# A change to a kernel

A Trainium2 kernel in Tile. Each change is traced through the code before it is run; then its result is given, and at the end why.

## The inputs

From the reference program:

~~~python
D_MODEL = 1024
BATCH = 1
SEQ = 512
DEPTH = 2
GRID_W = 64
CTX_LEN = 256
HEAD_DIM = 64
BRANCH_WIDTH = D_MODEL // 2
FOURIER_GROUP_DIM = 64
FOURIER_GROUPS = BRANCH_WIDTH // FOURIER_GROUP_DIM
CONV_WIDTH = BRANCH_WIDTH
CONV_KERNEL = 31
GQA_Q_HEADS = BRANCH_WIDTH // HEAD_DIM
GQA_GROUP = 4
GQA_KV_HEADS = GQA_Q_HEADS // GQA_GROUP
DIFF_QK_DIM = HEAD_DIM
DIFF_V_DIM = 2 * HEAD_DIM
DIFF_HEADS = BRANCH_WIDTH // DIFF_V_DIM
N_BRANCH = 4
FFN_HIDDEN = -(-8 * D_MODEL // (3 * 256)) * 256
ROPE_BASE = 10000.0
AXIS_ROT_DIM = HEAD_DIM // 2
Q_BLOCK = 128
EPS = 1e-6
LN_EPS = 1e-5
_IN_SIZES = (BRANCH_WIDTH,
             2 * CONV_WIDTH,
             GQA_Q_HEADS * HEAD_DIM,
             GQA_KV_HEADS * HEAD_DIM,
             GQA_KV_HEADS * HEAD_DIM,
             DIFF_HEADS * 2 * DIFF_QK_DIM,
             DIFF_HEADS * 2 * DIFF_QK_DIM,
             DIFF_HEADS * DIFF_V_DIM,
             N_BRANCH * D_MODEL)
IN_COLS = sum(_IN_SIZES)
~~~

The reference program's inputs, by name, type and shape:

~~~text
x: float32 [1, 512, 1024]
c: float32 [1, 1024]
ctx: float32 [1, 256, 1024]
c_ctx: float32 [1024]
w_ada: float32 [2, 1024, 6144]
b_ada: float32 [2, 6144]
norm_mix: float32 [2, 1024]
w_in: float32 [2, 1024, 7936]
w_four: float32 [2, 512, 1024]
conv_w: float32 [2, 31, 512]
conv_b: float32 [2, 512]
conv_ln_g: float32 [2, 512]
conv_ln_b: float32 [2, 512]
w_conv: float32 [2, 512, 1024]
q_norm: float32 [2, 64]
k_norm: float32 [2, 64]
w_gqa: float32 [2, 512, 1024]
lam_q1: float32 [2, 64]
lam_k1: float32 [2, 64]
lam_q2: float32 [2, 64]
lam_k2: float32 [2, 64]
diff_norm: float32 [2, 128]
w_diff: float32 [2, 512, 1024]
w_out: float32 [2, 1024, 1024]
norm_ffn: float32 [2, 1024]
w_ffn1: float32 [2, 1024, 2816]
w_ffn3: float32 [2, 1024, 2816]
w_ffn2: float32 [2, 2816, 1024]
final_norm: float32 [1024]
~~~

## The kernel

This version passes the check below. Parts that the changes do not touch are left out, as marked.

~~~python
import math
from contextlib import ExitStack
import numpy as np
import concourse.bass as bass
import concourse.tile as tile
from concourse import mybir
from concourse.masks import make_identity
from concourse._compat import with_exitstack
F32 = mybir.dt.float32
F32R = mybir.dt.float32r
AF = mybir.ActivationFunctionType
ALU = mybir.AluOpType
AX = mybir.AxisListType
PSUM = bass.MemoryType.PSUM
DRAM = bass.MemoryType.DRAM
P = 128
D = 1024
NC_ = D // P
X = 512
CT = 256
NTOK = X + CT
DEPTH = 2
FF = 2816
NF = FF // P
KT = 31
EPS = 1e-6
LN_EPS = 1e-5
UB = X + KT - 1 + CT + KT - 1
AB = UB - (KT - 1)
CO = X + KT - 1
OFF_F, OFF_C, OFF_GQ, OFF_GK, OFF_GV, OFF_DQ, OFF_DK, OFF_DV, OFF_G = (
    0, 512, 1536, 2048, 2176, 2304, 2816, 3328, 3840)
def segs(lo, hi):
    out = []
    if lo < X:
        out.append((lo, min(hi, X), 0))
    if hi > X:
        out.append((max(lo, X), hi, 1))
    return out
@with_exitstack
def block_kernel(ctx: ExitStack, tc: tile.TileContext, x, c, ctx_in, c_ctx, w_ada, b_ada, norm_mix, w_in,
# ... lines 42 to 44 left out
    nc = tc.nc
    cp = ctx.enter_context(tc.tile_pool(name="cp", bufs=1))
    hp = ctx.enter_context(tc.tile_pool(name="hp", bufs=1))
    accp = ctx.enter_context(tc.tile_pool(name="accp", bufs=8))
    wp = ctx.enter_context(tc.tile_pool(name="wp", bufs=4))
    tp = ctx.enter_context(tc.tile_pool(name="tp", bufs=3))
    smp = ctx.enter_context(tc.tile_pool(name="smp", bufs=6))
    dp = ctx.enter_context(tc.tile_pool(name="dp", bufs=1, space=DRAM))
    def ttile(n=512, name="t"):
        t = tp.tile([P, 512], F32, tag="t", name=name)
        return t[:, :n]
    ident = cp.tile([P, P], F32, name="ident")
    make_identity(nc, ident)
    ones2 = cp.tile([P, 2], F32, name="ones2")
    nc.vector.memset(ones2, 1.0)
    half2 = cp.tile([P, 2], F32, name="half2")
    nc.vector.memset(half2, 0.0)
    nc.vector.memset(half2[0:64, 0:1], 1.0)
    nc.vector.memset(half2[64:128, 1:2], 1.0)
    mean1 = cp.tile([P, 1], F32, name="mean1")
    nc.vector.memset(mean1, 1.0 / 512)
    mhalf = cp.tile([P, 16], F32, name="mhalf")
    nc.vector.memset(mhalf, -0.5)
    cosT = cp.tile([P, X], F32, name="cosT")
    sinT = cp.tile([P, X], F32, name="sinT")
    cols = cp.tile([P, 4, P], F32, name="cols")
    sil = cp.tile([P, NC_, 32], F32, name="sil")
    neglam = cp.tile([P, DEPTH], F32, name="neglam")
    xd = dp.tile([NC_, P, NTOK], F32, name="xd")
    C_BADA, C_NM, C_NF = 0, 96, 112
    mods = {}
    def col(g, i):
        return cols[:, g, i:i + 1]
    psx = ctx.enter_context(ExitStack())
    def ada_steps(l, b, ptile, wtile):
        pa = ptile()
        for k in range(NC_):
            for j in range(4):
                w = wtile()
                c0 = b * 2048 + j * 512
                nc.sync.dma_start(w, w_ada[l, k * P:(k + 1) * P, c0:c0 + 512])
                nc.tensor.matmul(pa[32 * j:32 * j + 32, :512], lhsT=sil[:, k, :], rhs=w,
                                 start=(k == 0), stop=(k == NC_ - 1), tile_position=(0, 32 * j))
            yield
        row = ttile(name="adarow")
        nc.vector.tensor_copy(row, pa[:, :512])
        pt = ptile()
        for q in range(4):
            nc.tensor.transpose(pt[:, q * P:(q + 1) * P], row[:, q * P:(q + 1) * P], ident)
        if b == 0:
            mods[l] = cp.tile([P, 48, 2], F32, tag=f"mod{l}", name=f"mod{l}")
        m = mods[l]
        src = pt[:, :512].rearrange("p (q j r) -> p j q r", q=4, j=4, r=32)[:, :, :, 0:2]
# ... lines 98 to 101 left out
        def fold(o, cn):
            for r in range(2):
                nc.vector.tensor_scalar(m[:, o:o + 8, r], m[:, o:o + 8, r], 1.0, None, op0=ALU.add)
                nc.vector.tensor_mul(m[:, o:o + 8, r], m[:, o:o + 8, r], cols[:, 0, cn + 8 * l:cn + 8 * l + 8])
# ... lines 106 to 113 left out
    with ExitStack() as st:
        ip = st.enter_context(tc.tile_pool(name="ip", bufs=1, reuse_waits="tile"))
        ps = st.enter_context(tc.tile_pool(name="ips", bufs=8, space=PSUM, reuse_waits="tile"))
        rows = [ip.tile([P, P], F32, name=f"rows{g}") for g in range(4)]
# ... lines 118 to 134 left out
        xrow = ip.tile([P, 6, D], F32, name="xrow")
        nc.scalar.dma_start(xrow[:, 0:4], x.rearrange("o (t p) d -> p (o t) d", p=P))
        nc.scalar.dma_start(xrow[:, 4:6], ctx_in.rearrange("o (t p) d -> p (o t) d", p=P))
        for g in (3, 0, 1, 2):
            pc = ps.tile([P, 512], F32, tag="T", name="pc")
# ... lines 140 to 142 left out
        th = smp.tile([P, 16], F32, tag="sil", name="th")
# ... lines 144 to 152 left out
        for cch in range(NC_):
            xc = accp.tile([P, NTOK], F32, tag="acc", name="xT")
            for lo, hi in ((0, 384), (384, 768)):
                pt = ps.tile([P, 512], F32, tag="T", name="ptx")
# ... lines 157 to 160 left out
        for _ in ada_steps(0, 0, lambda: ps.tile([P, 512], F32, tag="T", name="pa"), lambda: ip.tile([P, 512], F32, tag="wada", name="wada", bufs=16)):
# ... lines 162 to 164 left out
        lamv = ip.tile([P, 4, DEPTH, 64], F32, name="lamv")
        for i, v in enumerate((lam_q1, lam_k1, lam_q2, lam_k2)):
            nc.scalar.dma_start(lamv[:, i], v.unsqueeze(0).to_broadcast([P, DEPTH, 64]))
        lq = ip.tile([P, 2, DEPTH, 64], F32, name="lq")
        ls = ip.tile([P, 2, DEPTH], F32, name="ls")
# ... lines 170 to 177 left out
    def rstd(stat, n, scale, eps, name="r"):
        v = smp.tile([P, 16], F32, tag="var", name="var")
        nc.vector.tensor_scalar(v[:, :n], stat, scale, eps, op0=ALU.mult, op1=ALU.add)
        r = smp.tile([P, 16], F32, tag="rst", name=name)
        nc.gpsimd.tensor_tensor(r[:, :n], v[:, :n], mhalf[:, :n], op=ALU.pow)
        return r
    def norm_range(bank, xs, h, mod, oA, oB, lo, hi):
        nt = (hi - lo) // P
        acc = ttile(hi - lo, "nacc")
# ... lines 187 to 193 left out
        pst = bank()
# ... lines 195 to 208 left out
    def wsplit(st, n):
        wh = wp.tile([P, 4, P], F32R, tag="wh", name="wh")
        nc.scalar.copy(wh[:, :n], st[:, :n])
        wl = wp.tile([P, 4, P], F32R, tag="wl", name="wl")
        lastv[0] = nc.vector.tensor_sub(wl[:, :n], st[:, :n], wh[:, :n]).ins
        return [(wh[:, i], wl[:, i]) for i in range(n)]
    def wload(W, r0, c0, nk):
        res = []
        for kb in range(0, nk, 4):
            n = min(4, nk - kb)
            s = wp.tile([P, 4, P], F32, tag="ws", name="ws", bufs=3)
            nc.sync.dma_start(s[:, :n], W[r0 + kb * P:r0 + (kb + n) * P, c0:c0 + P].rearrange("(c p) n -> p c n", p=P))
            res += wsplit(s, n)
        return res
    def mm3(o, ws, xh, xl):
        n = len(ws)
        for k in range(n):
            wh, wl = ws[k]
            nc.tensor.matmul(o, lhsT=wh, rhs=xh(k), start=(k == 0), stop=False)
            nc.tensor.matmul(o, lhsT=wh, rhs=xl(k), start=False, stop=False)
            nc.tensor.matmul(o, lhsT=wl, rhs=xh(k), start=False, stop=(k == n - 1))
    clk = [0.0]
    lastv = [None]
    def mm3g(o, ws, xh, xl):
        n = len(ws)
        cols_ = o.shape[-1]
        for k in range(n):
            wh, wl = ws[k]
            nc.tensor.matmul(o, lhsT=wh, rhs=xh(k), start=(k == 0), stop=False)
            nc.tensor.matmul(o, lhsT=wh, rhs=xl(k), start=False, stop=False)
            nc.tensor.matmul(o, lhsT=wl, rhs=xh(k), start=False, stop=(k == n - 1))
            if k % 2 == 1:
                clk[0] += 6 * cols_ / 2400.0
                yield 6 * cols_ / 2400.0
    def drain(g):
        for _ in g:
            pass
    for l in range(DEPTH):
        last = l == DEPTH - 1
        NT = X if last else NTOK
# ... lines 249 to 253 left out
        with ExitStack() as st:
            sp = st.enter_context(tc.tile_pool(name="sp", bufs=8, reuse_waits="tile"))
            pp = st.enter_context(tc.tile_pool(name="pp", bufs=1, space=PSUM, reuse_waits="tile"))
            def stile(shape, dt=F32, name="s"):
                n = 1
                for d in shape:
                    n *= d
                t = sp.tile([P, 2 * NTOK], dt, tag="s", name=name)
                v = t[:, :n]
                if len(shape) == 2:
                    v = v.rearrange("p (a b) -> p a b", a=shape[0])
                if len(shape) == 3:
                    v = v.rearrange("p (a b c) -> p a b c", a=shape[0], b=shape[1])
                return v
            def etile(n=NTOK, name="e"):
                t = sp.tile([P, NTOK], F32, tag="e", name=name, bufs=3)
                return t[:, :n]
            def fbank():
                return pp.tile([P, 512], F32, tag="f", name="pf", bufs=2)
            def bank():
                return pp.tile([P, 512], F32, tag="T", name="pT", bufs=2)
            def sbank():
                return pp.tile([P, 2, NTOK], F32, tag="S", name="pS", bufs=1)
            h = hp.tile([P, 2, NC_, NTOK], F32R, tag="h", name="h")
# ... lines 278 to 281 left out
            def hh(lo, hi):
                return (lambda k: h[:, 0, k, lo:hi]), (lambda k: h[:, 1, k, lo:hi])
            def gt_tile(n):
                t = sp.tile([P, halves[0][1]], F32, tag="g", name="tg", bufs=2)
                return t[:, :n]
            def unit(ws, lo, hi):
                o = fbank()
                mm3(o[:, :hi - lo], ws, *hh(lo, hi))
                return o[:, :hi - lo]
            r52 = [(0, X)] if last else [(0, X), (X, NTOK)]
            NU = X + KT - 1 if last else UB
            NA = X if last else AB
            def utile(n, name):
                return sp.tile([P, NU], F32, tag="u", name=name, bufs=5)[:, :n]
# ... lines 296 to 299 left out
            NTAP = 5
# ... lines 301 to 303 left out
                def tap(t):
                    if t == 0:
                        box["a"] = utile(NA, "ca")
                        ca.append(box["a"])
                    a = box["a"]
                    u = ub[cch][:, t:t + NA]
                    w = cols[:, cw, 4 * t + cch:4 * t + cch + 1]
                    if t == 0:
                        nc.vector.tensor_scalar(a, u, w, col(3, 4 * l + cch), op0=ALU.mult, op1=ALU.add)
                    else:
                        nc.vector.scalar_tensor_tensor(a, u, w, a, op0=ALU.mult, op1=ALU.add)
                tapq.extend((lambda t=t: tap(t)) for t in range(KT))
            def run_taps(n):
                with tc.issue_after(lastv[0]):
                    for _ in range(min(n, len(tapq))):
                        tapq.pop(0)()
# ... lines 320 to 336 left out
            NR = 384 if not last else 256
            zs = stile([4, NR], name="zs")
            zd = stile([4, NR], name="zd")
            zm = smp.tile([P, 4, 2], F32, tag="zm", name="zm", bufs=1)
# ... lines 341 to 367 left out
            def gate_units(b, yh):
                res = []
                for n in range(NC_):
                    box = {}
                    for hi_, (lo, hi) in enumerate(halves):
                        def f(n=n, lo=lo, hi=hi, hi_=hi_, box=box):
                            if hi_ == 0:
                                box["g"] = wload(w_in[l], 0, OFF_G + b * D + n * P, NC_)
                                box["y"] = wload((w_four, w_conv, w_gqa, w_diff)[b][l], 0, n * P, 4)
                                if b == 0:
                                    macc.append(accp.tile([P, NTOK], F32, tag="acc", name="macc"))
                            pg = fbank()[:, :hi - lo]
                            yield from mm3g(pg, box["g"], *hh(lo, hi))
                            tg = gt_tile(hi - lo)
                            nc.scalar.activation(tg, pg, AF.Tanh, scale=0.5)
                            py = fbank()[:, :hi - lo]
                            yield from mm3g(py, box["y"], lambda k: yh[k][:, 0, lo:hi], lambda k: yh[k][:, 1, lo:hi])
                            m = macc[n][:, lo:hi]
                            if b == 0:
                                nc.vector.scalar_tensor_tensor(m, tg, 1.0, py, op0=ALU.add, op1=ALU.mult)
                            else:
                                nc.vector.scalar_tensor_tensor(tg, tg, 1.0, py, op0=ALU.add, op1=ALU.mult)
                                nc.vector.tensor_add(m, m, tg)
                        res.append(f)
                return res
            def rot_rope(src, o):
                rot = ttile(X, "rot")
                for bl in range(4):
                    nc.gpsimd.dma_start(rot[bl * 32:bl * 32 + 32], src[(bl ^ 1) * 32:(bl ^ 1) * 32 + 32, :X])
                nc.vector.tensor_mul(rot, rot, sinT)
                nc.vector.tensor_mul(src[:, :X], src[:, :X], cosT)
                nc.vector.tensor_add(o[:, :X], src[:, :X], rot)
            def split(src, n, name):
                y = stile([2, NTOK], F32R, name)
                nc.scalar.copy(y[:, 0, :n], src[:, :n])
                nc.vector.tensor_sub(y[:, 1, :n], src[:, :n], y[:, 0, :n])
                return y
            def split_q(e, n):
                y = stile([2, NTOK], F32R, "qhl")
                for a in range(2):
                    p0, p1 = slice(64 * a, 64 * a + 64), slice(64 - 64 * a, 128 - 64 * a)
                    nc.scalar.copy(y[p0, a, :n], e[p0, :n])
                    nc.vector.tensor_sub(y[p1, a, :n], e[p0, :n], y[p0, a, :n])
                return y
            def split_k(e):
                ys = [stile([2, NTOK], F32R, "khl") for _ in range(2)]
                for a in range(2):
                    p0, p1 = slice(64 * a, 64 * a + 64), slice(64 - 64 * a, 128 - 64 * a)
                    for p_ in (p0, p1):
                        nc.scalar.copy(ys[0][p_, a], e[p0])
                        nc.vector.tensor_sub(ys[1][p_, a], e[p0], ys[0][p0, a])
                return ys
            def qk_gqa(ws, hs, gcol, isq, res):
                n = hs[-1][1]
                e = sp.tile([P, NT], F32, tag="qe", name="qe", bufs=1) if isq else etile(name="ke")
                sqs = []
                for lo, hi in hs:
                    pu = fbank()[:, :hi - lo]
                    yield from mm3g(pu, ws, *hh(lo, hi))
                    sq = ttile(hi - lo, "sq")
                    nc.scalar.activation(sq, pu, AF.Square)
                    nc.scalar.activation(e[:, lo:hi], pu, AF.Copy, scale=gcol)
                    sqs.append((sq, lo, hi))
                rot_rope(e, e)
                yield None
                pst = bank()
                for sq, lo, hi in sqs:
                    for t in range(lo // P, hi // P):
# ... lines 436 to 439 left out
                if isq:
                    rq = smp.tile([P, 12], F32, tag="rq", name="rq", bufs=2)
# ... lines 442 to 453 left out
            def v_tok(ws, store):
                e = etile(name="vf")
                for lo, hi in kvh:
                    pu = fbank()[:, :hi - lo]
                    yield from mm3g(pu, ws, *hh(lo, hi))
                    nc.scalar.copy(e[:, lo:hi], pu)
                yield None
                for a, b in ((0, 4), (4, 6)):
                    pv = bank()
                    for t in range(a, b):
                        nc.tensor.transpose(pv[:, (t - a) * P:(t - a + 1) * P], e[:, t * P:(t + 1) * P], ident)
                    store(pv[:, :(b - a) * P], a, b)
            def scores(q, k, ks, t, ko, nk):
                S = sbank()
                for a in range(2):
                    cuts = [0, 512, NTOK] if a == 0 else [0, 256, NTOK]
                    for c0, c1 in zip(cuts, cuts[1:]):
                        c1 = min(c1, nk)
                        if c0 >= c1:
                            continue
                        for i in range(2):
                            clk[0] += (c1 - c0) / 2400.0
                            nc.tensor.matmul(S[:, a, c0:c1], lhsT=q[:, a, t * P:(t + 1) * P],
                                             rhs=k[i][:, ks[a], ko + c0:ko + c1], start=(i == 0), stop=(i == 1))
                return S
            def softmax_exp(S, nk, scale):
                nm = smp.tile([P, 2], F32, tag="nm", name="nm")
                ss = smp.tile([P, 2], F32, tag="ss", name="ss")
                nc.vector.reduce_max(nm, S[:, :, :nk], axis=AX.X, negate=True)
                if isinstance(scale, float):
                    nc.vector.tensor_scalar(nm, nm, scale, None, op0=ALU.mult)
                else:
                    nc.vector.tensor_mul(nm, nm, scale)
                es = []
                for a in range(2):
                    e = etile(nk, "e")
                    sc = scale if isinstance(scale, float) else scale[:, a:a + 1]
                    nc.scalar.activation(e, S[:, a, :nk], AF.Exp, bias=nm[:, a:a + 1], scale=sc, accum_out=ss[:, a:a + 1])
                    es.append(e)
                nc.vector.reciprocal(ss, ss)
                return es, ss
            def transp(e, pt, i, nkt):
                clk[0] += nkt * 0.107
                for a in range(0, nkt, 4):
                    b = min(nkt, a + 4)
                    pb = bank()
                    for t in range(a, b):
                        nc.tensor.transpose(pb[:, (t - a) * P:(t - a + 1) * P], e[:, t * P:(t + 1) * P], ident)
                    src = pb[:, :(b - a) * P].rearrange("p (t q) -> p t q", q=P)
                    nc.scalar.copy(pt[:, 0, a:b, i], src)
                    nc.vector.tensor_sub(pt[:, 1, a:b, i], src, pt[:, 0, a:b, i])
            def pttile():
                t = sp.tile([P, 2, 6, 2 * P], F32R, tag="pt", name="pt", bufs=1)
                return t, t.rearrange("p w k (i q) -> p w k i q", i=2)
            def krange(t):
                return (0, NTOK) if t < 4 else (X, CT)
            yc = []
            def conv_ln():
                chs = ca
                accs = [etile(name="cs")]
                rr = [(0, X, 0)] if last else [(0, X, 0), (X, NTOK, CO)]
                s = accs[0]
                for a, b, o in rr:
                    nc.vector.tensor_add(s[:, a:b], chs[0][:, o:o + b - a], chs[1][:, o:o + b - a])
                    for i in (2, 3):
                        nc.vector.tensor_add(s[:, a:b], s[:, a:b], chs[i][:, o:o + b - a])
                vs = etile(name="vs")
                yield None
                for a, b, o in rr:
                    pm = bank()
                    nc.tensor.matmul(pm[:, :b - a], lhsT=mean1.to_broadcast([P, P]), rhs=s[:, a:b], start=True, stop=True)
                    for i in range(4):
                        nc.vector.tensor_sub(chs[i][:, o:o + b - a], chs[i][:, o:o + b - a], pm[:, :b - a])
                        if i == 0:
                            nc.scalar.activation(vs[:, a:b], chs[i][:, o:o + b - a], AF.Square)
                        else:
                            q = ttile(b - a, "csq")
                            nc.scalar.activation(q, chs[i][:, o:o + b - a], AF.Square)
                            nc.vector.tensor_add(vs[:, a:b], vs[:, a:b], q)
                    yield None
                    pst = bank()
                    nt = (b - a) // P
                    for t in range(nt):
                        nc.tensor.matmul(pst[:, t:t + 1], lhsT=vs[:, a + t * P:a + (t + 1) * P], rhs=ones2[:, 0:1],
                                         start=True, stop=True)
                    r = rstd(pst[:, :nt], nt, 1.0 / 512, LN_EPS)
                    yield None
                    pr = bank()
                    for t in range(nt):
                        nc.tensor.transpose(pr[:, t * P:(t + 1) * P], r[:, t:t + 1].to_broadcast([P, P]), ident)
                    for i in range(4):
                        v = chs[i][:, o:o + b - a]
                        nc.vector.tensor_mul(v, v, pr[:, :b - a])
                for i in range(4):
                    for a, b, o in rr:
                        v = chs[i][:, o:o + b - a]
                        nc.scalar.activation(v, v, AF.Identity, scale=col(3, 8 + 4 * l + i), bias=col(3, 16 + 4 * l + i))
                        t = ttile(b - a, "ct")
                        nc.scalar.activation(t, v, AF.Tanh)
                        nc.vector.scalar_tensor_tensor(v, t, 1.0, v, op0=ALU.add, op1=ALU.mult)
            def conv_split():
                rr = [(0, X, 0)] if last else [(0, X, 0), (X, NTOK, CO)]
                for i in range(4):
                    y = stile([2, NTOK], F32R, "yc")
                    for a, b, o in rr:
                        v = ca[i][:, o:o + b - a]
                        nc.scalar.copy(y[:, 0, a:b], v)
                        nc.vector.tensor_sub(y[:, 1, a:b], v, y[:, 0, a:b])
                    yc.append(y)
            def ytile(name):
                return sp.tile([P, NT], F32, tag="y", name=name, bufs=4 if last else 2)
            def park(ys, name):
                if last:
                    return
                for i in range(2):
                    if i < len(ys) and not isinstance(ys[i], tuple):
                        d = dp.tile([P, NTOK], F32, name=f"{name}{i}")
                        nc.gpsimd.dma_start(d, ys[i])
                        ys[i] = (d,)
            def unpark(ys, name):
                res = [None] * 4
                for i in (2, 3, 0, 1):
                    y = ys[i]
                    if isinstance(y, tuple):
                        t = ytile(name)
                        nc.gpsimd.dma_start(t, y[0])
                        y = t
                    res[i] = split(y, NT, name)
                return res
            def proj_q(j, res):
                yield from qk_gqa(wload(w_in[l], 0, OFF_GQ + j * P, NC_), halves, col(3, 42 + l), True, res)
# ... lines 585 to 590 left out
            def store_vg(pv, a, b):
                src = pv.rearrange("p (t g d) -> p t g d", g=2, d=64)
                nc.scalar.copy(vg[:, a:b, :, 0:64], src)
                nc.vector.tensor_sub(vg[:, a:b, :, 64:128], src, vg[:, a:b, :, 0:64])
# ... lines 595 to 598 left out
            ust = sp.tile([P, 2, 3, X], F32, tag="pt", name="us", bufs=1)
            us = [ust[:, i] for i in range(2)]
            for kt, isd, so in nkt:
# ... lines 602 to 609 left out
                if mid:
                    gi = 1 if so else 0
                    pz = bank()
                    for cch in range(4):
                        nc.tensor.matmul(pz[0:1, cch * P:(cch + 1) * P], lhsT=zm[:, cch, gi:gi + 1], rhs=c64,
                                         start=True, stop=True)
                    nc.scalar.copy(us[kt // 3][0:1, kt % 3], pz[0:1])
            yhl = []
            for cch in range(4):
                y = stile([2, NTOK], F32R, "yf")
                po = bank()
                for kt in range(4):
                    nc.tensor.matmul(po, lhsT=us[kt // 3][:, kt % 3, cch * P:(cch + 1) * P], rhs=dft[kt // 2][:, kt % 2],
                                     start=(kt == 0), stop=(kt == 3))
                nc.scalar.copy(y[:, 0, 0:X], po)
                nc.vector.tensor_sub(y[:, 1, 0:X], po, y[:, 0, 0:X])
                if not last:
                    po = bank()
                    for kt in range(4, 6):
                        nc.tensor.matmul(po[:, :CT], lhsT=us[kt // 3][:, kt % 3, cch * P:(cch + 1) * P],
                                         rhs=dftb[:, 1 + kt - 4], start=(kt == 4), stop=(kt == 5))
                    nc.scalar.copy(y[:, 0, X:], po[:, :CT])
                    nc.vector.tensor_sub(y[:, 1, X:], po[:, :CT], y[:, 0, X:])
                yhl.append(y)
                run_taps(3)
            four_units = gate_units(0, yhl)
            kg = split_k(kgn[0])
            q0 = split_q(qs[0][0], NT)
            class Filler:
                def __init__(self, gens, cost, quanta):
                    self.g = list(gens)
                    self.rate = cost / quanta
                    self.b = 0.0
                    self.pend = []
                    self.side = []
                def pump(self):
                    for e in list(self.side):
                        if e[1] <= clk[0]:
                            try:
                                next(e[0])
                                e[1] = clk[0] + 2.5
                            except StopIteration:
                                self.side.remove(e)
                def park(self, g, gap=2.5):
                    self.side.append([g, clk[0] + gap])
                def done(self):
                    if self.pend:
                        self.g.insert(0, self.pend.pop(0))
                def chunk(self):
                    try:
                        c_ = next(self.g[0])
                    except StopIteration:
                        self.g.pop(0)
                        self.done()
                        return 0.0
                    if c_ is None:
                        self.park(self.g.pop(0))
                        self.done()
                        return 0.0
                    return c_
                def run(self, w):
                    self.b += self.rate * w
                    self.pump()
                    while self.g and self.b > 0.3:
                        self.b -= self.chunk()
                        self.pump()
                def flush(self):
                    while self.g:
                        self.chunk()
                        self.pump()
                    while self.side:
                        drain(self.side.pop(0)[0])
            def cost(nmm, rr):
                return sum(nmm * (hi - lo) / 2400.0 for lo, hi in rr)
            def pairup(us):
                k = len(halves)
                def both(i):
                    for f in us[i:i + k]:
                        yield from f()
                return [both(i) for i in range(0, len(us), k)]
            steps = [(j, t) for j in range(4) for t in range(nqt)]
            def wt(t):
                return 1.0 if t < 4 else 0.45
            def proj_dk(hd, box):
                ws = wload(w_in[l], 0, OFF_DK + hd * P, NC_)
                e = etile(name="kd")
                for lo, hi in kvh:
                    pu = fbank()[:, :hi - lo]
                    yield from mm3g(pu, ws, *hh(lo, hi))
                    nc.scalar.copy(e[:, lo:hi], pu)
                rot_rope(e, e)
                box["k"] = split_k(e)
            def proj_dq(hd, box):
                ws = wload(w_in[l], 0, OFF_DQ + hd * P, NC_)
                e = sp.tile([P, NT], F32, tag="qe", name="qe", bufs=1)
                for lo, hi in halves:
                    pu = fbank()[:, :hi - lo]
                    yield from mm3g(pu, ws, *hh(lo, hi))
                    nc.scalar.copy(e[:, lo:hi], pu)
                rot_rope(e, e)
                box["q"] = split_q(e, NT)
            def proj_dv(hd, box):
                def store_vd(pv, a, b):
                    if a == 0:
                        box["v"] = stile([2, 6, P], F32R, "vd")
                    v = box["v"]
                    src = pv.rearrange("p (t d) -> p t d", d=P)
                    nc.scalar.copy(v[:, 0, a:b], src)
                    nc.vector.tensor_sub(v[:, 1, a:b], src, v[:, 0, a:b])
                yield from v_tok(wload(w_in[l], 0, OFF_DV + hd * P, NC_), store_vd)
            def od_norm(o):
                sqs = []
                for lo, hi in halves:
                    sq = ttile(hi - lo, "osq")
                    nc.scalar.activation(sq, o[:, lo:hi], AF.Square)
                    sqs.append(sq)
                yield None
                rs = []
                for sq, (lo, hi) in zip(sqs, halves):
                    nt = (hi - lo) // P
                    pst = bank()
                    for t in range(nt):
                        nc.tensor.matmul(pst[:, t:t + 1], lhsT=sq[:, t * P:(t + 1) * P], rhs=ones2[:, 0:1],
                                         start=True, stop=True)
                    rs.append(rstd(pst[:, :nt], nt, 1.0 / P, EPS))
                yield None
                yield None
                for r, (lo, hi) in zip(rs, halves):
                    pr = bank()
                    for t in range((hi - lo) // P):
                        nc.tensor.transpose(pr[:, t * P:(t + 1) * P], r[:, t:t + 1].to_broadcast([P, P]), ident)
                    nc.vector.scalar_tensor_tensor(o[:, lo:hi], o[:, lo:hi], col(3, 40 + l),
                                                   pr[:, :hi - lo], op0=ALU.mult, op1=ALU.mult)
                    yield None
                hd = yd.index(o)
                if hd < 2:
                    park1(yd, hd, "ydd")
            def park1(ys, i, name):
                if last:
                    return
                d = dp.tile([P, NTOK], F32, name=f"{name}{i}")
                nc.gpsimd.dma_start(d, ys[i])
                ys[i] = (d,)
            yg, yd = [], []
            with tc.manual_schedule(engines={mybir.EngineType.PE}):
                fill = Filler([proj_q(1, qs[1])] + pairup(four_units), 8 * cost(36, halves) + 3 * cost(24, halves),
                              sum(wt(t) for _, t in steps) + 2.0)
                qcur = {0: (q0, qs[0][1])}
                box = {}
                def issue(i):
                    j, t = steps[i]
                    ko, nk = krange(t)
                    q, rq = qcur[j]
                    S = scores(q, kg, (j // 2, j // 2), t, ko, nk)
                    return softmax_exp(S, nk, rq[:, 2 * t:2 * t + 2])
                fill.run(1.4)
                nxt = issue(0)
                fill.run(0.6)
                for i, (j, t) in enumerate(steps):
                    run_taps(2)
                    if t == 0:
                        y = ytile("yg")
                        yg.append(y)
                    ko, nk = krange(t)
                    k0, nkt_ = ko // P, nk // P
                    es, ss = nxt
                    for a in range(2):
                        nc.vector.tensor_scalar(es[a], es[a], ss[:, a:a + 1], None, op0=ALU.mult)
                    if i + 1 < len(steps):
                        nxt = issue(i + 1)
                    else:
                        fill.flush()
                        drain(proj_dk(0, box))
                    if t % 2 == 0:
                        pvs = pp.tile([P, 512], F32, tag="pv", name="pv", bufs=1)
                    pt, pt5 = pttile()
                    for a in range(2):
                        transp(es[a], pt5, a, nkt_)
                        fill.run(wt(t) * (0.25 if a == 0 else 0.45))
                    if i + 1 == len(steps):
                        drain(proj_dq(0, box))
                    c0 = (t % 2) * 256
                    for w in range(2):
                        for kt in range(nkt_):
                            nc.tensor.matmul(pvs[:, c0:c0 + 256], lhsT=vg[:, k0 + kt, j // 2], rhs=pt[:, w, kt],
                                             start=(kt == 0 and w == 0), stop=(kt == nkt_ - 1 and w == 1))
                    if t % 2 == 1:
                        lo = (t - 1) * P
                        tb = ttile(512, "pvb")
                        nc.scalar.copy(tb[0:64], pvs[64:128])
                        for a in range(2):
                            sl = lambda z: z.rearrange("p (t a q) -> p a t q", t=2, a=2)[:, a]
                            nc.vector.tensor_add(y[64 * a:64 * a + 64, lo:lo + 256].rearrange("p (t q) -> p t q", t=2),
                                                 sl(tb[0:64]), sl(pvs[0:64]))
                    if t == nqt - 2 and j < 3:
                        assert len(qs[j + 1]) == 2, (j, t)
                        qcur[j + 1] = (split_q(qs[j + 1][0], NT), qs[j + 1][1])
                        if j < 2:
                            qs.append([])
                            fill.pend.append(proj_q(j + 2, qs[j + 2]))
                    clk[0] += nkt_ * 0.214
                    fill.run(wt(t) * 0.3)
                    if t == nqt - 1 and j < 2:
                        park1(yg, j, "ygd")
                run_taps(len(tapq))
                ygh = unpark(yg, "ygh")
                dv = proj_dv(0, box)
                for c_ in dv:
                    if c_ is None:
                        break
                gu = pairup(gate_units(2, ygh))
                per = sum(wt(t) for t in range(nqt - 1)) + 1.0
                fill = Filler(gu[:2], 2 * cost(36, halves), per)
                fill.park(conv_ln(), 0.0)
                drain(dv)
                def issue(i):
                    t = steps[i][1]
                    ko, nk = krange(t)
                    S = scores(box["q"], box["k"], (0, 1), t, ko, nk)
                    return softmax_exp(S, nk, 0.125)
                nxt = issue(0)
                fill.run(1.0)
                for i, (hd, t) in enumerate(steps):
                    if t == 0:
                        o = ytile("yd")
                        yd.append(o)
                        v = box["v"]
                    ko, nk = krange(t)
                    k0, nkt_ = ko // P, nk // P
                    es, ss = nxt
                    nc.vector.tensor_mul(ss[:, 1:2], ss[:, 1:2], neglam[:, l:l + 1])
                    nc.scalar.activation(es[1], es[1], AF.Copy, scale=ss[:, 1:2])
                    nc.vector.scalar_tensor_tensor(es[0], es[0], ss[:, 0:1], es[1], op0=ALU.mult, op1=ALU.add)
                    if t < nqt - 1:
                        nxt = issue(i + 1)
                        fill.run(wt(t) * 0.4)
                    elif hd < 3:
                        while fill.g:
                            fill.chunk()
                        drain(proj_dk(hd + 1, box))
                    if t % 2 == 0:
                        pt, pt5 = pttile()
                    transp(es[0], pt5, t % 2, nkt_)
                    if t < nqt - 1:
                        fill.run(wt(t) * 0.6)
                    elif hd < 3:
                        drain(proj_dq(hd + 1, box))
                        dv = proj_dv(hd + 1, box)
                        for c_ in dv:
                            if c_ is None:
                                break
                    if t % 4 == 0:
                        pvs = pp.tile([P, 512], F32, tag="pv", name="pv", bufs=1)
                    if t % 2 == 1:
                        c0 = (t % 4 - 1) * P
                        for i_, (vi, pi) in enumerate(((0, 0), (1, 0), (0, 1))):
                            for kt in range(nkt_):
                                nc.tensor.matmul(pvs[:, c0:c0 + 256], lhsT=v[:, vi, k0 + kt], rhs=pt[:, pi, kt],
                                                 start=(kt == 0 and i_ == 0), stop=(kt == nkt_ - 1 and i_ == 2))
                        clk[0] += nkt_ * 0.32
                    if t % 4 == 3 or t == nqt - 1:
                        lo = (t // 4) * 512
                        n = (t + 1) * P - lo
                        nc.scalar.copy(o[:, lo:lo + n], pvs[:, :n])
                    if t == nqt - 1:
                        fill.park(od_norm(o))
                        if hd < 3:
                            drain(dv)
                            nxt = issue(i + 1)
                            fill.g = gu[2 * hd + 2:2 * hd + 4]
                            fill.b = 0.0
                            fill.run(1.0)
                fill.flush()
            conv_split()
            ada = []
            if l == 0:
                ada = [ada_steps(0, b, lambda: sbank().rearrange("p a b -> p (a b)"), lambda: etile(512, "wada")) for b in (1, 2)]
            def dense(units):
                for f in units:
                    drain(f())
                    for _ in range(2):
                        if ada:
                            try:
                                next(ada[0])
                            except StopIteration:
                                ada.pop(0)
# ... lines 896 to 898 left out
        with ExitStack() as st:
            gp = st.enter_context(tc.tile_pool(name="gp", bufs=14, reuse_waits="tile"))
            pf = st.enter_context(tc.tile_pool(name="pf", bufs=1, space=PSUM, reuse_waits="tile"))
            def fbank():
                return pf.tile([P, 512], F32, tag="f", name="pf", bufs=5)
            def tbank():
                return pf.tile([P, 512], F32, tag="T", name="pT", bufs=2)
            mg = []
            xT = []
            oh = [(0, 256), (256, 512)] if last else [(0, X), (X, NTOK)]
            for n in range(NC_):
                mg.append(gp.tile([P, 2, NTOK], F32R, tag="g", name="mg"))
# ... lines 911 to 914 left out
            for n in range(NC_):
                xc = accp.tile([P, NTOK], F32, tag="acc", name="xT")
                nc.gpsimd.dma_start(xc[:, :NT], xd[n, :, :NT])
                xT.append(xc)
            def resid(pu, n, lo, hi, og):
                for a, b, rr in segs(lo, hi):
                    nc.vector.scalar_tensor_tensor(xT[n][:, a:b], pu[:, a - lo:b - lo], mod[:, og + n, rr:rr + 1],
                                                   xT[n][:, a:b], op0=ALU.mult, op1=ALU.add)
            h = hp.tile([P, 2, NC_, NTOK], F32R, tag="h", name="h")
# ... lines 924 to 931 left out
            if not last:
                ada = [ada_steps(l + 1, b, lambda: pf.tile([P, 512], F32, tag="ada", name="pa"),
                                 lambda: gp.tile([P, 512], F32, tag="wada", name="wada", bufs=4)) for b in range(3)]
            def ffn_up(f, g, rngs):
                w1 = wload(w_ffn1[l], 0, f * P, NC_)
                w3 = wload(w_ffn3[l], 0, f * P, NC_)
                for lo, hi in rngs:
                    p1 = fbank()[:, :hi - lo]
                    mm3(p1, w1, lambda k: h[:, 0, k, lo:hi], lambda k: h[:, 1, k, lo:hi])
                    t = gp.tile([P, 512], F32, tag="tf", name="tf", bufs=2)[:, :hi - lo]
# ... lines 942 to 948 left out
            for gi, grp_ in enumerate(groups):
                gt = []
                for f in grp_:
                    gt.append(gp.tile([P, 2, NTOK], F32R, tag="g", name="g"))
# ... lines 953 to 974 left out
            if last:
                gb = gp.tile([P, 2 * NTOK], F32, tag="g", name="gb")[:, :D]
                nc.gpsimd.dma_start(gb, final_norm.unsqueeze(0).to_broadcast([P, D]))
                for lo, hi in oh:
# ... lines 979 to 992 left out
                    for t in range(nt):
                        ot = gp.tile([P, 2 * NTOK], F32, tag="g", name="ot")
# ... lines 995 to 1002 left out
def _consts():
# ... lines 1004 to 1008 left out
    cs = np.cos(ang.astype(np.float64)).T
    sn = np.sin(ang.astype(np.float64)).T
    t_cos = np.tile(cs, (4, 1)).astype(np.float32)
    t_sin = np.concatenate([-sn, sn, -sn, sn], 0).astype(np.float32)
    def dft(L):
        n2 = L // 2
        k = np.arange(n2)[:, None]
        j = np.arange(L)[None, :]
        s = 1.0 / math.sqrt(L * 64)
        a = 2 * np.pi * ((k * j) % L) / L
        lo = -np.sin(a)
        lo[0] = 1.0 - 2.0 * (np.arange(L) % 2)
        return (np.concatenate([np.cos(a), lo], 0) * s).astype(np.float32)
# ... lines 1022 to 1026 left out
_INS = ['x', 'c', 'ctx', 'c_ctx', 'w_ada', 'b_ada', 'norm_mix', 'w_in', 'w_four', 'conv_w', 'conv_b', 'conv_ln_g',
        'conv_ln_b', 'w_conv', 'q_norm', 'k_norm', 'w_gqa', 'lam_q1', 'lam_k1', 'lam_q2', 'lam_k2', 'diff_norm',
        'w_diff', 'w_out', 'norm_ffn', 'w_ffn1', 'w_ffn3', 'w_ffn2', 'final_norm']
_CONSTS = ['t_cos', 't_sin', 't_dft', 't_dftc', 't_c64', 't_s64']
_OUTS = [((1, X, D), 'float32')]
def kernel(**inputs):
# ... lines 1033 to 1037 left out
    for name in _INS + _CONSTS:
        a = np.ascontiguousarray(consts[name] if name in consts else inputs[name])
        arrays[f"in_{name}_dram"] = a
        args.append(nc.dram_tensor(f"in_{name}_dram", a.shape, mybir.dt.from_np(a.dtype), kind="ExternalInput").ap())
    for i, (shape, dtype) in enumerate(_OUTS):
        args.append(nc.dram_tensor(f"out_{i}_dram", shape, mybir.dt.from_np(np.dtype(dtype)), kind="ExternalOutput").ap())
# ... lines 1044 to 1048 left out
~~~

## The check

Each version is built for the chip and then run in the instruction-level simulator with its race detector on. The run must end, and the outputs must be finite and agree with the reference within bounds. A version can fail by a data race, a semaphore race, a deadlock, NaN or inf, wrong values, a read of memory that it has not written, or a refusal by the build. The simulator fills memory that was never written with NaN and refuses most reads of bytes that still belong to an earlier tile. Tile gives a tile its slot at its first write; tiles of one tag take their slots in the order in which the code first writes them, while other ready work may be reordered; a deadlock over slots is found when the kernel is built.

## Change 1, to the kernel above

~~~diff
--- before.py
+++ after.py
@@ -48,7 +48,7 @@
     accp = ctx.enter_context(tc.tile_pool(name="accp", bufs=8))
     wp = ctx.enter_context(tc.tile_pool(name="wp", bufs=4))
     tp = ctx.enter_context(tc.tile_pool(name="tp", bufs=3))
-    smp = ctx.enter_context(tc.tile_pool(name="smp", bufs=6))
+    smp = ctx.enter_context(tc.tile_pool(name="smp", bufs=3))
     dp = ctx.enter_context(tc.tile_pool(name="dp", bufs=1, space=DRAM))
     def ttile(n=512, name="t"):
         t = tp.tile([P, 512], F32, tag="t", name=name)
@@ -393,7 +393,7 @@
             def rot_rope(src, o):
                 rot = ttile(X, "rot")
                 for bl in range(4):
-                    nc.gpsimd.dma_start(rot[bl * 32:bl * 32 + 32], src[(bl ^ 1) * 32:(bl ^ 1) * 32 + 32, :X])
+                    nc.scalar.dma_start(rot[bl * 32:bl * 32 + 32], src[(bl ^ 1) * 32:(bl ^ 1) * 32 + 32, :X])
                 nc.vector.tensor_mul(rot, rot, sinT)
                 nc.vector.tensor_mul(src[:, :X], src[:, :X], cosT)
                 nc.vector.tensor_add(o[:, :X], src[:, :X], rot)
@@ -490,7 +490,6 @@
                     sc = scale if isinstance(scale, float) else scale[:, a:a + 1]
                     nc.scalar.activation(e, S[:, a, :nk], AF.Exp, bias=nm[:, a:a + 1], scale=sc, accum_out=ss[:, a:a + 1])
                     es.append(e)
-                nc.vector.reciprocal(ss, ss)
                 return es, ss
             def transp(e, pt, i, nkt):
                 clk[0] += nkt * 0.107
@@ -510,34 +509,32 @@
             yc = []
             def conv_ln():
                 chs = ca
-                accs = [etile(name="cs")]
                 rr = [(0, X, 0)] if last else [(0, X, 0), (X, NTOK, CO)]
-                s = accs[0]
                 for a, b, o in rr:
-                    nc.vector.tensor_add(s[:, a:b], chs[0][:, o:o + b - a], chs[1][:, o:o + b - a])
+                    s = ttile(b - a, "cs")
+                    nc.vector.tensor_add(s, chs[0][:, o:o + b - a], chs[1][:, o:o + b - a])
                     for i in (2, 3):
-                        nc.vector.tensor_add(s[:, a:b], s[:, a:b], chs[i][:, o:o + b - a])
-                vs = etile(name="vs")
-                yield None
-                for a, b, o in rr:
+                        nc.vector.tensor_add(s, s, chs[i][:, o:o + b - a])
+                    yield 7.0
                     pm = bank()
-                    nc.tensor.matmul(pm[:, :b - a], lhsT=mean1.to_broadcast([P, P]), rhs=s[:, a:b], start=True, stop=True)
+                    nc.tensor.matmul(pm[:, :b - a], lhsT=mean1.to_broadcast([P, P]), rhs=s, start=True, stop=True)
+                    vs = ttile(b - a, "vs")
                     for i in range(4):
                         nc.vector.tensor_sub(chs[i][:, o:o + b - a], chs[i][:, o:o + b - a], pm[:, :b - a])
                         if i == 0:
-                            nc.scalar.activation(vs[:, a:b], chs[i][:, o:o + b - a], AF.Square)
+                            nc.scalar.activation(vs, chs[i][:, o:o + b - a], AF.Square)
                         else:
                             q = ttile(b - a, "csq")
                             nc.scalar.activation(q, chs[i][:, o:o + b - a], AF.Square)
-                            nc.vector.tensor_add(vs[:, a:b], vs[:, a:b], q)
-                    yield None
+                            nc.vector.tensor_add(vs, vs, q)
+                    yield 7.0
                     pst = bank()
                     nt = (b - a) // P
                     for t in range(nt):
-                        nc.tensor.matmul(pst[:, t:t + 1], lhsT=vs[:, a + t * P:a + (t + 1) * P], rhs=ones2[:, 0:1],
+                        nc.tensor.matmul(pst[:, t:t + 1], lhsT=vs[:, t * P:(t + 1) * P], rhs=ones2[:, 0:1],
                                          start=True, stop=True)
                     r = rstd(pst[:, :nt], nt, 1.0 / 512, LN_EPS)
-                    yield None
+                    yield 7.0
                     pr = bank()
                     for t in range(nt):
                         nc.tensor.transpose(pr[:, t * P:(t + 1) * P], r[:, t:t + 1].to_broadcast([P, P]), ident)
@@ -646,8 +643,7 @@
                     for e in list(self.side):
                         if e[1] <= clk[0]:
                             try:
-                                next(e[0])
-                                e[1] = clk[0] + 2.5
+                                e[1] = clk[0] + (next(e[0]) or 2.5)
                             except StopIteration:
                                 self.side.remove(e)
                 def park(self, g, gap=2.5):
@@ -753,7 +749,7 @@
             yg, yd = [], []
             with tc.manual_schedule(engines={mybir.EngineType.PE}):
                 fill = Filler([proj_q(1, qs[1])] + pairup(four_units), 8 * cost(36, halves) + 3 * cost(24, halves),
-                              sum(wt(t) for _, t in steps) + 2.0)
+                              sum(wt(t) for _, t in steps) + 3.0)
                 qcur = {0: (q0, qs[0][1])}
                 box = {}
                 def issue(i):
@@ -762,21 +758,25 @@
                     q, rq = qcur[j]
                     S = scores(q, kg, (j // 2, j // 2), t, ko, nk)
                     return softmax_exp(S, nk, rq[:, 2 * t:2 * t + 2])
-                fill.run(1.4)
+                fill.run(2.2)
                 nxt = issue(0)
-                fill.run(0.6)
+                fill.run(0.8)
                 for i, (j, t) in enumerate(steps):
                     run_taps(2)
                     if t == 0:
+                        sbs = {}
                         y = ytile("yg")
                         yg.append(y)
                     ko, nk = krange(t)
                     k0, nkt_ = ko // P, nk // P
                     es, ss = nxt
-                    for a in range(2):
-                        nc.vector.tensor_scalar(es[a], es[a], ss[:, a:a + 1], None, op0=ALU.mult)
+                    nc.vector.reciprocal(ss, ss)
+                    sb = smp.tile([P, 2, 64], F32, tag="sb", name="sb", bufs=2)
+                    nc.gpsimd.tensor_copy(sb, ss.unsqueeze(2).to_broadcast([P, 2, 64]))
+                    sbs[t % 2] = sb
                     if i + 1 < len(steps):
                         nxt = issue(i + 1)
+                        fill.run(wt(t) * 0.25)
                     else:
                         fill.flush()
                         drain(proj_dk(0, box))
@@ -785,7 +785,7 @@
                     pt, pt5 = pttile()
                     for a in range(2):
                         transp(es[a], pt5, a, nkt_)
-                        fill.run(wt(t) * (0.25 if a == 0 else 0.45))
+                        fill.run(wt(t) * (0.2 if a == 0 else 0.3))
                     if i + 1 == len(steps):
                         drain(proj_dq(0, box))
                     c0 = (t % 2) * 256
@@ -797,10 +797,14 @@
                         lo = (t - 1) * P
                         tb = ttile(512, "pvb")
                         nc.scalar.copy(tb[0:64], pvs[64:128])
+                        pr = bank()
+                        for u_ in range(2):
+                            nc.tensor.transpose(pr[:, u_ * P:(u_ + 1) * P], sbs[u_].rearrange("p a d -> p (a d)"), ident)
                         for a in range(2):
                             sl = lambda z: z.rearrange("p (t a q) -> p a t q", t=2, a=2)[:, a]
                             nc.vector.tensor_add(y[64 * a:64 * a + 64, lo:lo + 256].rearrange("p (t q) -> p t q", t=2),
                                                  sl(tb[0:64]), sl(pvs[0:64]))
+                        nc.vector.tensor_mul(y[:, lo:lo + 256], y[:, lo:lo + 256], pr[:, :256])
                     if t == nqt - 2 and j < 3:
                         assert len(qs[j + 1]) == 2, (j, t)
                         qcur[j + 1] = (split_q(qs[j + 1][0], NT), qs[j + 1][1])
@@ -808,7 +812,7 @@
                             qs.append([])
                             fill.pend.append(proj_q(j + 2, qs[j + 2]))
                     clk[0] += nkt_ * 0.214
-                    fill.run(wt(t) * 0.3)
+                    fill.run(wt(t) * 0.25)
                     if t == nqt - 1 and j < 2:
                         park1(yg, j, "ygd")
                 run_taps(len(tapq))
@@ -834,12 +838,16 @@
                         o = ytile("yd")
                         yd.append(o)
                         v = box["v"]
+                        rss = []
                     ko, nk = krange(t)
                     k0, nkt_ = ko // P, nk // P
                     es, ss = nxt
-                    nc.vector.tensor_mul(ss[:, 1:2], ss[:, 1:2], neglam[:, l:l + 1])
-                    nc.scalar.activation(es[1], es[1], AF.Copy, scale=ss[:, 1:2])
-                    nc.vector.scalar_tensor_tensor(es[0], es[0], ss[:, 0:1], es[1], op0=ALU.mult, op1=ALU.add)
+                    rs = smp.tile([P, 2], F32, tag="rs", name="rs", bufs=5)
+                    nc.vector.reciprocal(rs, ss)
+                    nc.vector.scalar_tensor_tensor(ss[:, 1:2], rs[:, 1:2], neglam[:, l:l + 1], ss[:, 0:1],
+                                                   op0=ALU.mult, op1=ALU.mult)
+                    nc.vector.scalar_tensor_tensor(es[0], es[1], ss[:, 1:2], es[0], op0=ALU.mult, op1=ALU.add)
+                    rss.append(rs)
                     if t < nqt - 1:
                         nxt = issue(i + 1)
                         fill.run(wt(t) * 0.4)
@@ -870,7 +878,12 @@
                     if t % 4 == 3 or t == nqt - 1:
                         lo = (t // 4) * 512
                         n = (t + 1) * P - lo
+                        pr = bank()
+                        for u_ in range(n // P):
+                            nc.tensor.transpose(pr[:, u_ * P:(u_ + 1) * P],
+                                                rss[t // 4 * 4 + u_][:, 0:1].to_broadcast([P, P]), ident)
                         nc.scalar.copy(o[:, lo:lo + n], pvs[:, :n])
+                        nc.vector.tensor_mul(o[:, lo:lo + n], o[:, lo:lo + n], pr[:, :n])
                     if t == nqt - 1:
                         fill.park(od_norm(o))
                         if hd < 3:
~~~

### Trace

1. The hunks, in order:
 - `smp` goes from 6 to 3 slots per tag (`sil`, `var`, `rst`, `nm`, `ss`).
 - `rot_rope` DMAs move to the scalar queue.
 - `softmax_exp` loses its reciprocal.
 - `conv_ln` takes `s` and `vs` from tag `t` (3 slots) per range, not tag `e`, and yields 7.0.
 - `pump` uses the yielded value as the gap.
 - Filler quanta become +3.0, with runs 2.2 and 0.8; the GQA step becomes .25/.2/.3/.25.
 - GQA: new tag `sb` [P,2,64] with 2 slots, a gpsimd copy, a T bank `pr`, and a multiply into `y`.
 - Diff: new tag `rs` with 5 slots, a new factor formula, a T bank `pr`, and a multiply into `o`.

2. `smp` liveness. `ss` is held from `softmax_exp` into the next step, so two are live; `nm` likewise. `rst`: `od_norm` keeps two (`rs.append(rstd(...))`, two halves) over yields, and `conv_ln` keeps one over `yield 7.0`. That is three of three. Can a fourth be requested? Two `od_norm` generators would have to overlap. One needs about five gaps of 2.5, or 12.5 us of `clk`. In layer 0 a head advances `clk` by 2*36*768/2400 = 23 from gates plus about 17 from attention, and in the last layer by about 15 plus 11. No overlap, so three suffice. The rstd uses of `norm_range` and `qk_gqa` are partly left out.

3. `rot_rope`. It is a plain fp32 SBUF to SBUF copy with no cast or transpose. The Trainium skill's DMA page permits a plain copy from SP or ACT and says the queues share the same engines. `rot` is read by `tensor_mul(rot, rot, sinT)` and `src` is overwritten afterwards; Tile tracks both as tile accesses.

4. `conv_ln` arithmetic. Old code summed both ranges first; new code sums the second range after normalising the first. Ranges are chs columns 0..511 and 542..797, disjoint, so the second sum still sees unmodified data. `vs[:, t*P:...]` is now range-local, and `s` has width b-a. Both match. The final activations still follow both ranges.

5. Tag `t` for deadlock. Resume 1 of `conv_ln`: the PE reads `s`, then `vs` and `q` are taken. Suppose `od_norm` has its two `sq` live: `s`+2 fills the tag. `vs` gets the slot of `s` after the mean matmul; `q` must wait for an `sq`, freed by the `pst` matmuls of `od_norm`. Does the PE first reach something that needs `q`? Only the `pst` of `conv_ln` does, 7.0 of `clk` later, while `od_norm` resumes at 2.5. `pump` walks the list in order, `conv_ln` first, so a single `clk` jump above 7 could invert this. Such jumps are the undisturbed drains of `proj_dk`, `proj_dq` and `proj_dv` at a head's end; `od_norm(o)` is parked only after them, and the previous one is finished (step 2). `flush` pops side entries in order, but six gaps of 7 are 42 us (21 in the last layer) against four heads of about 40 (27), so `conv_ln` has ended by head 3. Closed.

6. `pump`: `next(e[0]) or 2.5` gives 7.0 for `conv_ln`, 2.5 for None. StopIteration still reaches the except.

7. The assert `len(qs[j + 1]) == 2`. Per step .25+.2+.3+.25 = 1.0, plus 3.0 at the start, matches the quanta. Layer 0: cost 8*11.52+3*7.68 = 115.2, quanta 22.6, rate 5.1. `proj_q(1)` costs 7.68 and ends inside the 2.2 run (11.2). At j=0, t=4, 7.34 quanta have run: 37.4-7.68 = 29.7, or 2.58 units, so 4.8 of a unit remains, then 7.68 for `proj_q(2)`: 12.5 out of about 25 before the next assert. At j=1: 62.4-15.4 = 47, 4.08 units, remaining 10.6+7.68 = 18.3 out of 25. Last layer: rate 4.04; 4.9+5.12 of 16.2, then 1.5+5.12. Spare is at least 6 us, against parking gaps of 2.5. Holds, as far as the tail of `qk_gqa` is printed.

8. GQA phase slots. `fill.run(wt(t) * 0.25)` now sits between scores i+1 and `transp(es[0])`. The second exp of i+1 waits for an `e` slot freed by that `transp`. Do the fill matmuls in front need an `e` tile? `proj_q` uses `qe`, gates use `g` and `acc`, so no. Tanh work may go ahead of the blocked exp. No cycle.

9. `sb`: written at t even and t odd, both read at t odd by `sbs[u_]`; 2 slots, released before the next even step. `nqt` is even. The copy reads SBUF only, legal for gpsimd. `sb` is [q, a*64+d], so its transpose is [a*64+d, q], equal to the row layout of `y` (`y[64 * a:...]`) and columns u*128+q. The scale commutes with the matmul over keys. `park1` comes after the multiply.

10. T banks, 2 slots: each new `pr` is filled by transposes and read by a vector multiply that depends only on earlier `pvs` work. No later PE instruction is needed. Each transpose covers 128 of 512 columns and needs no accumulation. Vector multiplies take one PSUM input each.

11. Diff algebra: ss1 = r1*neglam*s0; es0+es1*ss1, later times r0 = es0*r0+es1*r1*neglam. Equal to the old form. `ss[:, 0:1]` is unmodified when read. `rs`: at t=3 indices 0..3 are used, n=512; at t=5 indices 4,5, n=256; last layer t=3. In code order at most 4 of 5 slots are live. `rss` resets at t==0. `es[0]` is written with the same index as its own input.

12. Space. New: sb 2*512 = 1024, rs 5*32 = 160. Freed: 3*(64*3)+3*(32*2) = 768. Net +416 bytes. Printed layer-0 tags: h 49152, s 49152, e 9216, g 3072, u 5*3328 = 16640, qe 3072, pt 12288, y 6144, acc 24576, wp 22528, t 6144, cp about 8640, smp 2112: about 212736 of about 212800. Left-out lines may hold further persistent tiles (`c64`, `vg`), so the total cannot be closed; this margin is the real risk. The cut to 3 slots offsets most of the growth.

13. Weighing: values agree, slots and the assert hold by the printed lines. The riskiest new accesses are the `t` tiles held over yields, closed by the 7.0 against 2.5 gaps and by `park(od_norm(o))` coming after the drains. A refusal for space remains possible but is not shown. The forecast is a pass.

Verdict before the run: it passes the check (chance of passing: 77 in 100).

### Result

The version passed the check.

## Why change 1 passed

A near version deadlocked:

~~~text
DeadlockException: Deadlock detected!
Tile xT_9163 (needed by I-9164, InstDMACopy from kernel.py::932) is waiting for a slot of tag 'acc' of pool 'accp' (bufs=8); all of that tag's slots are held by macc_1952, macc_2144, macc_2390, macc_2828, macc_3095, macc_3535, macc_3815, macc_4053.
Tile e_4697 (needed by I-4698, InstActivation from kernel.py::491) is waiting for a slot of tag 'e' (without tag= or offset=, a tile's tag is its name) of pool 'sp' (bufs=3); all of that tag's slots are held by cs_4539, e_4695, vs_4546.
[cut]
~~~

From that version to this one:

~~~diff
--- before.py
+++ after.py
@@ -510,29 +510,27 @@
             def conv_ln():
                 chs = ca
-                accs = [etile(name="cs")]
                 rr = [(0, X, 0)] if last else [(0, X, 0), (X, NTOK, CO)]
-                s = accs[0]
                 for a, b, o in rr:
-                    nc.vector.tensor_add(s[:, a:b], chs[0][:, o:o + b - a], chs[1][:, o:o + b - a])
+                    s = ttile(b - a, "cs")
+                    nc.vector.tensor_add(s, chs[0][:, o:o + b - a], chs[1][:, o:o + b - a])
                     for i in (2, 3):
-                        nc.vector.tensor_add(s[:, a:b], s[:, a:b], chs[i][:, o:o + b - a])
-                vs = etile(name="vs")
-                yield 7.0
-                for a, b, o in rr:
+                        nc.vector.tensor_add(s, s, chs[i][:, o:o + b - a])
+                    yield 7.0
                     pm = bank()
-                    nc.tensor.matmul(pm[:, :b - a], lhsT=mean1.to_broadcast([P, P]), rhs=s[:, a:b], start=True, stop=True)
+                    nc.tensor.matmul(pm[:, :b - a], lhsT=mean1.to_broadcast([P, P]), rhs=s, start=True, stop=True)
+                    vs = ttile(b - a, "vs")
                     for i in range(4):
                         nc.vector.tensor_sub(chs[i][:, o:o + b - a], chs[i][:, o:o + b - a], pm[:, :b - a])
                         if i == 0:
-                            nc.scalar.activation(vs[:, a:b], chs[i][:, o:o + b - a], AF.Square)
+                            nc.scalar.activation(vs, chs[i][:, o:o + b - a], AF.Square)
                         else:
                             q = ttile(b - a, "csq")
                             nc.scalar.activation(q, chs[i][:, o:o + b - a], AF.Square)
-                            nc.vector.tensor_add(vs[:, a:b], vs[:, a:b], q)
+                            nc.vector.tensor_add(vs, vs, q)
                     yield 7.0
                     pst = bank()
                     nt = (b - a) // P
                     for t in range(nt):
-                        nc.tensor.matmul(pst[:, t:t + 1], lhsT=vs[:, a + t * P:a + (t + 1) * P], rhs=ones2[:, 0:1],
+                        nc.tensor.matmul(pst[:, t:t + 1], lhsT=vs[:, t * P:(t + 1) * P], rhs=ones2[:, 0:1],
                                          start=True, stop=True)
                     r = rstd(pst[:, :nt], nt, 1.0 / 512, LN_EPS)
~~~

The fragile spot is tag `e` of `sp`, which has three slots. In the message `cs_4539`, `vs_4546` and `e_4695` hold all three, and the activation for `e_4697` waits. `softmax_exp` needs two `e` tiles, and in the diff phase `es[0]` is combined with `es[1]`, so the first cannot move on without the second.

The near `conv_ln` keeps `cs` until the last mean matmul and `vs` until the last `pst` matmul. Those matmuls are in fixed PE order. `S` has `bufs=1`, so the next scores wait for the missing exponential; with the releasing matmuls placed behind them the cycle closes. This is likely the pair; the message is cut.

A full even diff step advances `clk` by about 4.23 + 1.28 + 0.64 = 6.15, if `nqt` is 6. A gap of 7.0 outlasts it, and with the two ranges of layer 0 the near version frees `cs` only at the third resume and `vs` at the fourth. The kernel before the change had the same `e` tiles, but `e[1] = clk[0] + 2.5` protected it.

Here `s = ttile(b - a, "cs")` and `vs = ttile(b - a, "vs")` move both to tag `t`, one range at a time, so `conv_ln` holds no `e` slot. The deciding rule, from code and message, is that when a slot held across a yield is freed by PE work and no other slot of the tag can come free, that PE work must be ordered before any PE work that depends on a tile waiting for the slot.

On a chip. No chip run of this version is shown, and a pass in the simulator leaves that open.

The trace in hindsight. The forecast was right. Step 5 came closest: it tested the three `t` slots held over yields, but never said that leaving tag `e` is what makes the gap of 7.0 safe, and it left out `rot`, which also takes a `t` slot.

Step 2 is false in "plus about 17 from attention" for layer 0: scores, `transp` and the value matmuls add about 13.45, and the three projections, left out there, add 3 * 7.68 = 23.04. Step 5's "four heads of about 40" repeats that count. Step 2's "`nm` likewise" is also false: the last readers of `nm` are the two exponentials of its own `softmax_exp`, and the next `nm` is first written from `S`, whose one slot those exponentials must free, so only one `nm` is live. The conclusion that three slots suffice is not affected.

The pass settles step 12's doubt about space and the assert of step 7, which rested on the left-out tail of `qk_gqa`.

To carry over. When a generator on a manually ordered engine gets longer gaps between resumes, list every tile it holds over a yield and check that the other users of that tag still get their slots before the engine reaches the releasing instruction.
